# A change to a kernel

A Trainium2 kernel in Tile. Each change is traced through the code before it is run; then its result is given, and at the end why.

## The inputs

From the reference program:

~~~python
D_MODEL = 1024
BATCH = 1
SEQ = 512
DEPTH = 1
HEAD_DIM = 64
NSA_HEADS = 8
NSA_KV = 2
SWA_HEADS = 8
SWA_KV = 1
CMP_STRIDE = 16
CMP_LEN = 2 * CMP_STRIDE
CMP_HIDDEN = 256
SEL_LEN = 64
SEL_TOPN = 16
SEL_LOCAL = 2
NSA_WINDOW = 512
SWA_WINDOW = 128
Q_BLOCK = 128
D_FF = 2816
ROPE_THETA = 10000.0
RMS_EPS = 1e-6
FFN_HALF = 0.5
NEG_INF = -1e30
FORCE = 1e9
NSA_Q_W = NSA_HEADS * HEAD_DIM
NSA_KV_W = NSA_KV * HEAD_DIM
NSA_GATE_W = 3 * NSA_HEADS
SWA_Q_W = SWA_HEADS * HEAD_DIM
SWA_KV_W = SWA_KV * HEAD_DIM
IN_WIDTHS = (NSA_Q_W, NSA_KV_W, NSA_KV_W, NSA_KV_W, NSA_KV_W, NSA_KV_W, NSA_KV_W, NSA_GATE_W,
             SWA_Q_W, SWA_KV_W, SWA_KV_W, D_MODEL, D_MODEL)
kernel_name = 'hybrid_nsa_swa_sink_macaron'
_drawn_inputs = setup_inputs
def setup_inputs(seed: int = 0) -> dict:
    key = jax.random.key(seed)
    ks = jax.random.split(key, 24)
    f32 = jnp.float32
    def w(k, shape, fan_in):
        return jax.random.normal(k, shape, f32) * fan_in ** -0.5
    def gain(k, shape):
        return 1.0 + 0.02 * jax.random.normal(k, shape, f32)
    w_in_width = sum(IN_WIDTHS)
    return {
        'x': jax.random.normal(ks[0], (BATCH, SEQ, D_MODEL), f32),
        'positions': jnp.broadcast_to(jnp.arange(SEQ, dtype=jnp.int32), (BATCH, SEQ)),
        'norm_ffn1': gain(ks[1], (DEPTH, D_MODEL)),
        'ffn1_gate': w(ks[2], (DEPTH, D_MODEL, D_FF), D_MODEL),
        'ffn1_up': w(ks[3], (DEPTH, D_MODEL, D_FF), D_MODEL),
        'ffn1_down': w(ks[4], (DEPTH, D_FF, D_MODEL), D_FF),
        'norm_mix': gain(ks[5], (DEPTH, D_MODEL)),
        'w_in': w(ks[6], (DEPTH, D_MODEL, w_in_width), D_MODEL),
        'cmp_pe_k': 0.1 * jax.random.normal(ks[7], (DEPTH, CMP_LEN, HEAD_DIM), f32),
        'cmp_k_w1': w(ks[8], (DEPTH, CMP_LEN * HEAD_DIM, CMP_HIDDEN), CMP_LEN * HEAD_DIM),
        'cmp_k_w2': w(ks[9], (DEPTH, CMP_HIDDEN, HEAD_DIM), CMP_HIDDEN),
        'cmp_pe_v': 0.1 * jax.random.normal(ks[10], (DEPTH, CMP_LEN, HEAD_DIM), f32),
        'cmp_v_w1': w(ks[11], (DEPTH, CMP_LEN * HEAD_DIM, CMP_HIDDEN), CMP_LEN * HEAD_DIM),
        'cmp_v_w2': w(ks[12], (DEPTH, CMP_HIDDEN, HEAD_DIM), CMP_HIDDEN),
        'swa_sinks': jax.random.normal(ks[13], (DEPTH, SWA_HEADS), f32),
        'w_branch_a': w(ks[14], (DEPTH, NSA_Q_W, D_MODEL), NSA_Q_W),
        'w_branch_b': w(ks[15], (DEPTH, SWA_Q_W, D_MODEL), SWA_Q_W),
        'w_out': w(ks[16], (DEPTH, D_MODEL, D_MODEL), D_MODEL),
        'norm_ffn2': gain(ks[17], (DEPTH, D_MODEL)),
        'ffn2_gate': w(ks[18], (DEPTH, D_MODEL, D_FF), D_MODEL),
        'ffn2_up': w(ks[19], (DEPTH, D_MODEL, D_FF), D_MODEL),
        'ffn2_down': w(ks[20], (DEPTH, D_FF, D_MODEL), D_FF),
        'norm_final': gain(ks[21], (D_MODEL,)),
    }
def setup_inputs(seed=0):
    import zlib
    import numpy as np
    out = dict(_drawn_inputs(seed))
    spreads = {}
    factors = {'norm_ffn1': 6.123,
     'norm_mix': 8.0,
     'cmp_pe_k': 8.0,
     'cmp_pe_v': 21.508,
     'swa_sinks': 64.0,
     'norm_ffn2': 7.318,
     'norm_final': 7.504}
    for name, (base, spread) in spreads.items():
        noise = np.random.default_rng([zlib.crc32(name.encode()), seed]).standard_normal(out[name].shape)
        drawn = base * np.exp(spread * noise) if base else spread * noise
        out[name] = jnp.asarray(drawn.astype(out[name].dtype))
    for name, factor in factors.items():
        out[name] = (out[name] * factor).astype(out[name].dtype)
    return out
~~~

## The kernel

This version passes the check below. Parts that the changes do not touch are left out, as marked.

~~~python
import math
from contextlib import ExitStack
import concourse.bass as bass
import concourse.tile as tile
from concourse import mybir
from concourse._compat import with_exitstack
F32 = mybir.dt.float32
F32R = mybir.dt.float32r
I32 = mybir.dt.int32
AF = mybir.ActivationFunctionType
OP = mybir.AluOpType
AX = mybir.AxisListType
S = 512
D = 1024
KD = D // 128
# ... lines 16 to 31 left out
FOUR_ORDER = 1, 5, 6, 3, 7, 2, 4
LAST_ROWS = 0, 1, 4, 5, 2, 3
LAST_ORDER = 0, 1, 4, 5, 2, 3
# ... lines 35 to 41 left out
    for _ in range(3):
# ... lines 43 to 50 left out
def f32(ap):
    return ap.bitcast(F32)
class Weights:
# ... lines 54 to 58 left out
        self.raw_pool = ctx.enter_context(tc.tile_pool(name="wraw", bufs=self.RAW))
        pool = ctx.enter_context(tc.tile_pool(name="wring", bufs=1))
        self.hi = pool.tile([128, self.SLOTS, 8, 128], F32R, name="whi")
        self.lo = pool.tile([128, self.SLOTS, 8, 128], F32R, name="wlo")
# ... lines 63 to 65 left out
        self.raw = []
# ... lines 67 to 79 left out
        raw, out = {}, {}
# ... lines 81 to 112 left out
            t = (self.raw_pool if n_raw < self.RAW else self.more).tile([128, 8, 128], F32, name="raw")
# ... lines 114 to 116 left out
    def place(self, i):
        s = i % self.SLOTS
        return self.apart[i] if i in self.apart else (self.hi[:, s], self.lo[:, s])
# ... lines 120 to 122 left out
        hi, lo = (w[:, k0:k1] for w in self.place(i))
        engine.tensor_tensor(lo, self.raw[i][:, k0:k1], f32(hi), op=OP.subtract)
    def split(self, i, k0, k1):
        self.high(i, k0, k1)
        self.low(i, k0, k1, self.nc.vector)
    def prep(self, n):
        while self.prepped <= n and self.prepped < len(self.blocks):
            i = self.prepped
            self.load(i + self.RAW + self.more_bufs - 1)
            self.split(i, 0, self.blocks[i][1])
            self.prepped += 1
# ... lines 134 to 143 left out
    def next(self):
        i = self.pos
        self.prep(i + self.AHEAD)
        self.pos += 1
        return self.place(i)
# ... lines 149 to 155 left out
def flat(t):
    return t.rearrange("p a b -> p (a b)")
# ... lines 158 to 209 left out
        self.at, self.count, self.where = [0.0] * n, 0, {}
# ... lines 211 to 215 left out
        self.at[i] = NEVER
    def give(self, key, at):
        self.at[self.where.pop(key)] = at
class Task:
    def __init__(self, us, emit, take, give, rank):
        self.us, self.emit, self.take, self.give, self.rank = us, emit, take, give, rank
        self.left, self.next, self.after, self.ready, self.sources = 0, [], [], 0.0, []
class Schedule:
# ... lines 224 to 229 left out
    def add(self, us, emit, after=(), take=(), give=(), rank=0):
# ... lines 231 to 256 left out
    def run(self):
        ready = [t for t in self.tasks if t.left == 0]
        for _ in self.tasks:
# ... lines 260 to 269 left out
            _, t, e, end = best
# ... lines 271 to 287 left out
def layer(ctx, tc, a, out):
# ... lines 289 to 294 left out
    psum = ctx.enter_context(tc.tile_pool(name="psum", bufs=2, space=bass.MemoryType.PSUM))
    W = Weights(tc, ctx)
    ctx.enter_context(tc.manual_schedule())
    turn = [0]
    def acc(filler=True):
        turn[0] += 1
        return psum.tile([128, 512], F32, name="acc" if filler else ("acc", "o", "s")[turn[0] % 3])
    def tbank(dtype=F32):
        return psum.tile([128, 4, 128], dtype, name="tp")
    def pool(name, bufs=1, side="left"):
        return tc.tile_pool(name=name, bufs=bufs, side=side, reuse_waits="tile")
    def mm(out, lhsT, rhs, start, stop):
        tensor.matmul(out, lhsT, rhs, start=start, stop=stop)
    def split(hi, lo, src):
        scalar.copy(hi, src)
        vector.tensor_tensor(lo, src, f32(hi), op=OP.subtract)
# ... lines 311 to 349 left out
    def half(n, what, kh, f, nf):
# ... lines 351 to 376 left out
    def plan_ffn(n, begun=0, rows=()):
        lo, hi = UNITS.get(n, (0, 0))
        for (f0, f1), tiles in zip(THIRDS, TILES if n == 2 else THIRDS):
# ... lines 380 to 400 left out
            for d in range(KD):
                W.plan(cols(a[f"ffn{n}_down"], D, f0 * 128, f1 - f0, d * 128, 128), f1 - f0)
    def plan_in(c0, n, early=False):
        for c in range(c0, c0 + n, 128):
            W.plan(cols(a["w_in"], WIN, 0, KD, c, 128), KD, early)
# ... lines 406 to 425 left out
    for d in range(KD):
# ... lines 427 to 430 left out
    for d in range(KD):
        W.plan(cols(a["w_out"], D, 0, KD, d * 128, 128), KD)
    plan_ffn(2, rows=[THIRDS[2][0] + j for j in LAST_ROWS])
    uh = main.tile([128, KD, S], F32R, name="uh")
    ul = main.tile([128, KD, S], F32R, name="ul")
    G = main.tile([128, 16, S], F32R, name="G")
    sqacc = main.tile([128, S], F32, name="sqacc")
    r_b = main.tile([128, S], F32, name="r_b")
# ... lines 439 to 444 left out
    gpsimd.affine_select(ident, ones, pattern=[[-1, 128]], compare_op=OP.is_equal, fill=0.0, base=0,
# ... lines 446 to 460 left out
    def build_masks():
        gpsimd.memset(mask_n, 0.0)
        gpsimd.affine_select(mask_n, mask_n, pattern=[[-1, 512]], compare_op=OP.is_ge, fill=BIG, base=384,
                             channel_multiplier=1)
        gpsimd.memset(mask_s, 0.0)
        gpsimd.affine_select(mask_s, mask_s, pattern=[[-1, 256]], compare_op=OP.is_ge, fill=BIG, base=128,
                             channel_multiplier=1)
        gpsimd.affine_select(mask_s, mask_s, pattern=[[1, 256]], compare_op=OP.is_gt, fill=BIG, base=0,
                             channel_multiplier=-1)
        gpsimd.memset(mask_c, 0.0)
        gpsimd.affine_select(mask_c, mask_c, pattern=[[128, 4], [-16, 32]], compare_op=OP.is_ge, fill=BIG,
                             base=-31, channel_multiplier=1)
        gpsimd.affine_select(seen, ones[:, :1], pattern=[[0, 1]], compare_op=OP.is_ge, fill=0.0, base=-31,
# ... lines 474 to 483 left out
    def rope_tables(p, inv, pc):
# ... lines 485 to 492 left out
        def times_rounded(dst, src, by):
            vector.tensor_scalar(dst, src, by, MAGIC, op0=OP.mult, op1=OP.add)
            vector.tensor_scalar(dst, dst, MAGIC, None, op0=OP.subtract)
        def less(dst, f, part, src):
            vector.scalar_tensor_tensor(dst, f, -part, src, op0=OP.mult, op1=OP.add)
        yield
# ... lines 499 to 502 left out
        yield
        for part in TWO_PI_PARTS:
            less(ang, k, part, ang)
        yield
        for part, c in zip(TWO_PI_PARTS, WRAP_PARTS):
# ... lines 508 to 510 left out
            yield
# ... lines 512 to 514 left out
        yield
# ... lines 516 to 523 left out
    def norm_in(d, norm):
        g = gains[:, norm, d:d + 1]
        scalar.activation(uh[:, d], h[:, d], AF.Identity, scale=g)
        vector.scalar_tensor_tensor(ul[:, d], h[:, d], g, f32(uh[:, d]), op0=OP.mult, op1=OP.subtract)
        square(d)
    square_tag = ["z"]
    def square(d):
        if d == 0:
            scalar.activation(sqacc, h[:, d], AF.Square)
        else:
            sq = temp.tile([128, S], F32, name=square_tag[0])
            scalar.activation(sq, h[:, d], AF.Square)
            gpsimd.tensor_tensor(sqacc, sqacc, sq, op=OP.add)
    def norm_col():
        ps = tbank()
        for t in range(4):
            mm(ps[:, 0, t:t + 1], sqacc[:, t * 128:(t + 1) * 128], ones[:, :1], True, True)
        return col_of(ps[:, 0, :4])
    def col_of(sums):
        v = temp.tile([128, 4], F32, name="nv", bufs=1)
        vector.tensor_scalar(v, sums, 1.0 / D, EPS, op0=OP.mult, op1=OP.add)
        y = temp.tile([128, 4], F32, name="ny", bufs=1)
        gpsimd.tensor_tensor(y, v, mhalf, op=OP.pow)
        b = temp.tile([128, 4], F32, name="nb", bufs=1)
# ... lines 548 to 550 left out
        col = temp.tile([128, 4], F32, name="rcol", bufs=1)
        vector.tensor_tensor(col, y, b, op=OP.mult)
        return col
    def norm_rows(col):
        dg = sqacc.rearrange("p (t c) -> p t c", t=4)
        for t in range(4):
            vector.tensor_scalar(dg[:, t], ident, col[:, t:t + 1], None, op0=OP.mult)
        ps = tbank()
        for t in range(4):
            mm(ps[:, t], ones, dg[:, t], True, True)
        scalar.copy(r_b, flat(ps))
# ... lines 562 to 568 stand in the diff
            mm(ps, wl[:, k], xh(k), False, k == n - 1)
    u_in = (lambda k: uh[:, k]), (lambda k: ul[:, k])
    g_in = (lambda k: G[:, k]), (lambda k: G[:, 8 + k])
    def swiglu(pg, pu, j):
        z = temp.tile([128, S], F32, name="z")
        vector.tensor_tensor(z, pg, r_b, op=OP.mult)
        s = temp.tile([128, S], F32, name="s")
        scalar.activation(s, z, AF.Silu)
        t = temp.tile([128, S], F32, name="t")
        vector.tensor_tensor(t, pu, r_b, op=OP.mult)
        g = temp.tile([128, S], F32, name="g")
        vector.tensor_tensor(g, s, t, op=OP.mult)
        split(G[:, j], G[:, 8 + j], g)
    both = {}
    def sums_of_u(n, k):
        g1, g2 = gains[:, n, k:k + 1], gains[:, n, 4 + k:5 + k]
        (h11, h12), (h21, h22) = ((h[:, d, :256], h[:, d, 256:]) for d in (k, 4 + k))
        b, p, q = (temp.tile([128, 2, 256], F32, name=name) for name in "zst")
        scalar.activation(b[:, 0], h12, AF.Identity, scale=g1)
        scalar.activation(b[:, 1], h22, AF.Identity, scale=g2)
        vector.scalar_tensor_tensor(p[:, 0], h11, g1, b[:, 0], op0=OP.mult, op1=OP.subtract)
        vector.tensor_tensor(p[:, 1], b[:, 1], p[:, 0], op=OP.add)
        vector.tensor_tensor(q[:, 0], b[:, 0], b[:, 1], op=OP.subtract)
        vector.scalar_tensor_tensor(q[:, 1], h21, g2, p[:, 1], op0=OP.mult, op1=OP.subtract)
        for i, x in ((0, p), (2, q)):
            split(both["hi"][:, k, i:i + 2], both["lo"][:, k, i:i + 2], x)
# ... lines 595 to 600 left out
    later, owed = [], []
    def settle(todo):
        for x in todo:
            x()
        todo.clear()
    def unit(j):
        banks = {n: psum.tile([128, 2, 256], F32, name=n) for n in ("acc", "o", "s")}
        home = {1: "acc", 2: "acc", 5: "s", 3: "s", 6: "o", 7: "o", 4: "o"}
        r0, r1 = (r_b[:, None, c:c + 256].to_broadcast([128, 2, 256]) for c in (0, 256))
        p = sqacc.rearrange("p (a c) -> p a c", a=2)
        u, w, z, t = (temp.tile([128, 2, 256], F32, name=name) for name in "stzg")
        tt = vector.tensor_tensor
        def gated(s, x, i):
            tt(x, s, x, op=OP.mult)
            hi, lo = (G[:, b:b + 2, i * 256:i * 256 + 256] for b in (j, 8 + j))
            later.append(lambda: scalar.copy(hi, x))
            owed.append(lambda: tt(lo, x, f32(hi), op=OP.subtract))
        def silu(x):
            later.append(lambda: scalar.activation(x, x, AF.Silu))
        for m in PRODUCTS:
            wh, wl = W.next()
            settle(later)
            xh, xl = right(m)
            ps = banks[home[m]]
            new = m in (1, 5, 6)
            for k in range(4):
                for i in range(2):
                    o, n = ps[:, i], 2 * k + i
                    for step, (a_, x) in enumerate(((wh, xh), (wh, xl), (wl, xh))):
                        tensor.matmul(o, a_[:, n], x(k), start=new and n == step == 0, stop=n == 7 and step == 2,
                                      skip_group_check=True)
            if m == 1:
                settle(owed)
# ... lines 634 to 636 left out
            if m == 5:
                tt(w, p, ps, op=OP.subtract)
# ... lines 639 to 644 left out
            if m == 3:
                tt(u, ps, u, op=OP.subtract)
# ... lines 647 to 653 left out
    def ffn(after, begun, side, sums, early):
        norm = {}
        def col():
            norm["col"] = col_of(sums)
        def rows():
            norm_rows(norm["col"])
            for j, b in enumerate(begun):
                swiglu(*b, j)
        lo, hi = UNITS[1]
        adds = unit_sums(1)
        for third, (f0, f1) in enumerate(THIRDS):
            f = f0 + (len(begun) if f0 == 0 else 0)
            while f < f1:
                if lo <= f < hi:
# ... lines 668 to 671 left out
                    if f > lo + 2:
                        next(early, None)
                    continue
                first = f == len(begun)
                pg = acc(False)
                mm3(pg, W.next(), u_in, KD, col if first else None)
                pu = acc(False)
                mm3(pu, W.next(), u_in, KD, rows if first else None)
                swiglu(pg, pu, f - f0)
                f += 1
                if third == 0:
                    if f == 8:
                        sums_of_u(0, 0)
                    next(side, None)
                    for _ in range(6):
                        next(adds, None)
                else:
                    next(early, None)
                    next(side, None)
            settle(later)
            settle(owed)
            for d in range(KD):
                po = acc(False)
                mm3(po, W.next(), g_in, f1 - f0)
                if third == 2 and d < KD - 1:
                    W.prep(W.pos + W.AHEAD)
                vector.scalar_tensor_tensor(h[:, d], po, 0.5, h[:, d], op0=OP.mult, op1=OP.add)
                if third == 0:
                    if d < 3:
                        sums_of_u(0, d + 1)
                    next(side, None)
                if third == 1 and d in (0, 2, 4, 6, 7):
                    next(early, None)
                if third == 2:
                    after(d)
        for g in (adds, side, early):
            for _ in g:
                pass
    hd = tc.dram_tile([KD, 128, S], F32, name="hd")
    with pool("h1") as h_pool, pool("temp1", 2) as temp, pool("tables") as tables, ExitStack() as starting:
        start = starting.enter_context(pool("start"))
        h = h_pool.tile([128, KD, S], F32, name="h")
        x = start.tile([128, 4, D], F32, name="x")
        rows = tables.tile([128, 128], F32, name="rows")
        posi = tables.tile([128, 128], I32, name="posi")
        w_in0 = start.tile([128, KD, 2, 256], F32, name="w_in0")
        nc.scalar.dma_start(rows[0:8], dram(a["norm_ffn1"], 0, [[128, 8], [1, 128]]))
        nc.scalar.dma_start(w_in0[:, 0:1, 0], cols(a["ffn1_gate"], DFF, 0, 1, 0, 256))
        scalar.copy(mhalf[:, 3:4], mhalf[:, 2:3])
        for d0, d1 in ((0, 1), (1, 2), (2, 4), (4, 6), (6, 8)):
            nc.sync.dma_start(x[:, :, d0 * 128:d1 * 128],
                              dram(a["x"], d0 * 128, [[D, 128], [128 * D, 4], [1, (d1 - d0) * 128]]))
            for i, n in enumerate(("ffn1_gate", "ffn1_up")):
# ... lines 725 to 727 left out
        def load_rest():
            for i, n in enumerate(("norm_mix", "norm_ffn2", "norm_final")):
                nc.sync.dma_start(rows[8 * i + 8:8 * i + 16], dram(a[n], 0, [[128, 8], [1, 128]]))
# ... lines 731 to 765 left out
        def begin(pairs, k, parts=range(3)):
# ... lines 767 to 785 left out
        for pairs, d in ((PAIRS[:2], 6), (PAIRS[:2], 7), (PAIRS[2:], 6), (PAIRS[2:], 7)):
# ... lines 787 to 806 left out
            both["hi"], both["lo"] = (sums_pool.tile([128, 4, 4, 256], F32R, name=n) for n in ("bhi", "blo"))
# ... lines 808 to 814 left out
    with ExitStack() as mixing:
        temp = mixing.enter_context(pool("temp2", 2))
# ... lines 817 to 842 left out
        def heads(ps, n=64):
# ... lines 844 to 852 left out
        hi, lo = W.next_pair()
        kcv_ps = [psum.tile([128, 512], F32, name=n)[:, None, :256] for n in "ooss"]
        for k in range(KD):
            for t in range(4):
                o, ts = kcv_ps[t][:, 0], slice(t * 128, t * 128 + 128)
# ... lines 858 to 860 left out
            if k == 3:
                col = norm_col()
# ... lines 863 to 879 left out
        def task(engines, emit, after=(), **kw):
# ... lines 881 to 910 left out
        def take_blocks(n):
            first = pos[0]
# ... lines 913 to 921 left out
        class Bank:
            def get(self, name, dtype=F32, shape=(128, 512)):
                if not hasattr(self, "ps"):
                    self.ps = psum.tile(list(shape), dtype, name=name)
                return self.ps
        def project(done):
            first, hi, lo = take_blocks(2)
            for t0 in (0, 2):
                b = Bank()
                for t in range(2):
                    ts = slice((t0 + t) * 128, (t0 + t) * 128 + 128)
# ... lines 933 to 955 left out
        def rope_tasks(src, t0, nt, nh, key, x, give=()):
# ... lines 957 to 961 left out
            x2 = task(either(us), lambda e: engine[e].tensor_tensor(r.o, r.o, r.b, op=OP.add), (x,), rank=-1)
# ... lines 963 to 1009 left out
        def q_done(slot0, wait=()):
            def done(t0, ps, b, x):
                key = slot0, t0
                r, _, x2 = rope_tasks(lambda: heads(ps()), t0, 2, 4, key, x, [(r_acc, b)])
# ... lines 1014 to 1018 left out
                lo = task(either(0.6), lambda e: engine[e].tensor_tensor(s.ql[..., 64:128], r.o, f32(s.ql[..., 0:64]),
# ... lines 1020 to 1063 left out
        def compress_in(ix):
            out = []
            for g in range(2):
# ... lines 1067 to 1075 left out
                def add(bank=bank, s=s):
# ... lines 1077 to 1079 left out
                    for par in range(2):
                        rows = slice(par * 64, par * 64 + 64)
# ... lines 1082 to 1093 left out
        def compress(ix, r, ins):
            b = Bank()
            first, hi, lo = take_blocks(2)
# ... lines 1097 to 1113 left out
            def sums():
                ps = bank.get("tp", F32, (128, 4, 128))
                for c in range(2):
                    mm(ps[:, c, 0:64], hid[:, c * 128:c * 128 + 128], s2, True, True)
# ... lines 1118 to 1168 left out
        def gate_early(d):
            first, hi, lo = take_blocks(1)
# ... lines 1171 to 1302 left out
        def attend(units):
            s_last = t_last = v_last = None
            for n, u in enumerate(units):
                ring = {2: r_pc, 3: r_pw}.get(u.ty, r_p)
                per = 4 if u.n <= 128 else 2 if u.n <= 256 else 1
                rank = n
                cs = []
                for h0 in range(0, 4, per):
                    hs = list(range(h0, h0 + per))
                    b = Bank()
                    first = h0 == 0
                    def s_emit(u=u, hs=hs, b=b, first=first):
                        if first:
# ... lines 1316 to 1319 left out
                    if first and u.ty < 2:
                        u.order = nsa_count[0]
                        nsa_count[0] += 1
                        after += {0: swa_turns, 1: p_free, 2: kcv_turns}.get(u.order, [])
                    s_last = task(("pe", pe_us), s_emit, after, rank=rank,
                                  take=[(r_s, b)] + ([(ring, u)] if first else []))
# ... lines 1326 to 1336 left out
                    cs.append(x)
                w = 32 if u.ty == 2 else 128
                for kb in range(u.nb):
                    b = Bank()
                    p = Turned()
                    def t_emit(u=u, kb=kb, b=b, w=w):
                        ps = b.get("tp", F32, (128, 4, 128))
                        for hd in range(4):
                            tensor.transpose(ps[:w, hd], u.p[:, hd, kb * w:kb * w + w], ident)
                    t_last = task(("pe", 0.45), t_emit, (t_last, *cs), rank=rank, take=[(r_tp, b)],
                                  give=[(ring, u)] if kb == u.nb - 1 else ())
                    if u.ty == 3 and kb == u.nb - 1:
                        swa_turns.append(t_last)
                    def high(b=b, p=p, w=w):
# ... lines 1351 to 1354 left out
                        scalar.copy(p.hi, flat(b.ps)[:w])
                    def low(b=b, p=p, w=w):
                        vector.tensor_tensor(p.lo, flat(b.ps)[:w], f32(p.hi), op=OP.subtract)
                    hi = task(("act", 0.59), high, (t_last,), rank=rank, take=[(r_pt, p)])
                    lo = task(("dve", 0.69), low, (hi,), rank=rank, give=[(r_tp, b)])
                    def value(u=u, kb=kb, p=p):
                        o = u.o.get("o")
                        if u.ty == 2:
                            mm(o, u.v(kb), p.both, False, True)
                            return
                        mm(o, u.v(kb), p.hi, kb == 0 and u.first, False)
                        mm(o, u.v(kb), p.lo, False, kb == u.nb - 1 and u.last)
                    v_last = task(("pe", 0.23 if u.ty == 2 else 0.455), value, (v_last, lo, *u.v_ready), rank=rank,
                                  give=[(r_pt, p)],
                                  take=[(r_o, u.o)] if kb == 0 and u.first else ())
                if not u.last:
                    continue
                t = Turned()
                def up(u=u, t=t):
                    t.up = att.tile([64, 2, 2, 128], F32, name="up")
                    scalar.copy(t.up.rearrange("p a b c -> p (a b c)"), u.o.ps[64:128])
# ... lines 1376 to 1382 left out
                x = task(("act", 0.41), lambda u=u, t=t: scalar.copy(G[:, u.slot, 0:256], flat(t.o)), (x,), rank=rank)
                task(either(0.37), lambda e, u=u, t=t: engine[e].tensor_tensor(
                    G[:, u.slot, 256:512], flat(t.o), f32(G[:, u.slot, 0:256]), op=OP.subtract), (x,), rank=rank,
# ... lines 1386 to 1390 left out
        W.pos = pos[0]
        W.prepped = pos[0] + 2
# ... lines 1393 to 1398 left out
        h = h_pool.tile([128, KD, S], F32, name="h")
# ... lines 1400 to 1403 left out
        with pool("merge", 2, side="right") as mp:
            mh, ml = (mp.tile([128, KD, S], F32R, name=n, bufs=1) for n in ("mh", "ml"))
            def load_z(d):
                z = mp.tile([128, S], F32, name="z%d" % (d // KD))
# ... lines 1408 to 1411 left out
            for d in range(KD):
                nc.sync.dma_start(h[:, d], hd[d])
                gates_z = [za, zb]
                if d + 1 < KD:
                    za = load_z(d + 1)
                if d not in GB_EARLY:
                    gates_z[1] = mp.tile([128, S], F32, name="z1")
                    ps = acc(False)
                    mm3(ps, W.next(), u_in, KD)
                    vector.tensor_tensor(gates_z[1], ps, r_b, op=OP.mult)
                if d + 1 in GB_EARLY:
                    zb = load_z(KD + d + 1)
                for z, x in zip(gates_z[::-1], (b_in, a_in)):
                    scalar.activation(z, z, AF.Sigmoid)
                    ps = acc(False)
                    mm3(ps.rearrange("p (t c) -> p t c", t=4), W.next(), x, 4)
# ... lines 1428 to 1430 left out
                split(mh[:, d], ml[:, d], y)
            m_in = (lambda k: mh[:, k]), (lambda k: ml[:, k])
            for d in range(KD):
                ps = acc(False)
                mm3(ps, W.next(), m_in, KD)
                vector.tensor_tensor(h[:, d], ps, h[:, d], op=OP.add)
                norm_in(d, 2)
    with pool("temp3", 2) as temp, pool("end") as end:
        o_t = end.tile([128, 4, D], F32, name="o_t")
        base = len(W.blocks) - 6
        left_hi = G.rearrange("p a b -> p (a b)")[:, :7168].rearrange("p (n m c) -> p n m c", n=4, m=7)
        left = {}
        def make_room():
            h_stack.close()
            left["lo"] = h_stack.enter_context(pool("left", side="right")).tile([128, 4, 7, 256], F32R, name="left")
        def make_room_again():
# ... lines 1447 to 1449 left out
            for j in range(2):
                W.apart[base + j] = apart[:, 0, j], apart[:, 1, j]
            left["g_b"] = tail.tile([128, D], F32, name="g_b")
        LEFT = {1: 0, 2: 1, 4: 2, 5: 3, 6: 4, 7: 5, 3: 6}
        def rows_of(j):
            return (G[:, 14], G[:, 15]) if j == 0 else (G[:, j], G[:, 8 + j])
        def gated(pg, pu, j, pairs):
            z = temp.tile([128, S], F32, name="z")
            vector.tensor_tensor(z, pg, r_b, op=OP.mult)
            s = temp.tile([128, S], F32, name="s")
            scalar.activation(s, z, AF.Silu)
            t = temp.tile([128, S], F32, name="t")
            vector.tensor_tensor(t, pu, r_b, op=OP.mult)
            if not pairs:
                g = temp.tile([128, 8, 256], F32, name="g", bufs=1).rearrange("p m c -> p (m c)")[:, :S]
                vector.tensor_tensor(g, s, t, op=OP.mult)
                split(*rows_of(j), g)
                return
            if j % 2 == 0:
                left["g"] = temp.tile([128, 8, 256], F32, name="g", bufs=1)
            g, p = left["g"], j // 2
            o = g[:, 1:3] if j % 2 else g[:, 0:8:7]
            vector.tensor_tensor(o, *(x.rearrange("p (i c) -> p i c", i=2) for x in (s, t)), op=OP.mult)
            if j % 2 == 0:
                return
            if j == 7:
                W.prep(W.pos + 3)
            operands(g, p)
        def operands(g, p):
            hi, lo = left_hi[:, p], left["lo"][:, p]
            vector.tensor_tensor(g[:, 3], g[:, 7], g[:, 2], op=OP.subtract)
            scalar.copy(hi[:, 0:4], g[:, 0:4])
            vector.tensor_tensor(g[:, 4], g[:, 3], g[:, 0], op=OP.subtract)
            vector.tensor_tensor(lo[:, 0:4], g[:, 0:4], f32(hi[:, 0:4]), op=OP.subtract)
            vector.tensor_tensor(g[:, 5], g[:, 0], g[:, 7], op=OP.subtract)
            vector.scalar_tensor_tensor(g[:, 6], g[:, 1], -1.0, g[:, 4], op0=OP.mult, op1=OP.subtract)
            scalar.copy(hi[:, 4:7], g[:, 4:7])
            vector.tensor_tensor(lo[:, 4:7], g[:, 4:7], f32(hi[:, 4:7]), op=OP.subtract)
        tokens = {}
        def sums_of_tokens(f):
            k, second = f // 2, f % 2
            tt, stt = vector.tensor_tensor, vector.scalar_tensor_tensor
            if not second:
                x, y = tokens["a"] = [temp.tile([128, S], F32, name="y") for _ in range(2)]
                for o, d in ((x, k), (y, 4 + k)):
                    tt(o, f32(uh[:, d]), f32(ul[:, d]), op=OP.add)
                p = tokens["p"] = temp.tile([128, 2, 256], F32, name="t")
                tt(p[:, 0], y[:, 256:], x[:, 256:], op=OP.subtract)
                tt(p[:, 1], x[:, :256], x[:, 256:], op=OP.subtract)
            else:
                (x, y), s1 = tokens["a"], tokens["p"][:, 0]
                p = temp.tile([128, 2, 256], F32, name="s")
                stt(p[:, 0], s1, -1.0, x[:, :256], op0=OP.mult, op1=OP.subtract)
                stt(p[:, 1], y[:, :256], -1.0, p[:, 0], op0=OP.mult, op1=OP.subtract)
            split(four_hi[:, k, 2 * second:2 * second + 2], four_lo[:, k, 2 * second:2 * second + 2], p)
# ... lines 1505 to 1511 stand in the diff
            def operand(m, k):
                if m in slot:
                    return four_hi[:, k, slot[m]], four_lo[:, k, slot[m]]
                d, c = {1: (0, 0), 2: (4, 0), 4: (4, 256)}[m]
                return uh[:, d + k, c:c + 256], ul[:, d + k, c:c + 256]
            def gated(o, s, i):
                later.append(lambda: vector.scalar_tensor_tensor(o, o, minus[:, i:i + 1], s, op0=OP.mult, op1=OP.mult))
            for m in FOUR_ORDER:
                new = m in (1, 5, 6)
                if new:
                    banks[home[m]] = [psum.tile([128, S], F32, name=home[m]) for _ in range(2)]
                for kk in range(2):
                    wh, wl = (x.rearrange("p (a b) c -> p a (b c)", a=2) for x in W.next())
                    settle(later)
                    for t in range(2):
                        c, ps = slice(t * 128, t * 128 + 128), banks[home[m]][t]
                        for k in range(2):
                            ah, al = (x[:, c] for x in operand(m, 2 * kk + k))
# ... lines 1530 to 1537 stand in the diff
                    nc.sync.dma_start(left["g_b"], dram(a["norm_final"], 0, [[0, 128], [1, D]]))
                if m in made:
                    x, n = made[m]
                    x += [temp.tile([128, S], F32, name=n) for _ in range(2)]
                for t in range(2):
                    ps = banks[home[m]][t]
                    if m == 1:
                        scalar.copy(p[t], ps)
                    if m == 5:
                        vector.tensor_tensor(w[t], ps, p[t], op=OP.add)
                    if m == 6:
# ... lines 1549 to 1551 left out
                    if m == 7:
                        vector.tensor_tensor(w[t], ps, w[t], op=OP.add)
                    if m == 2:
                        scalar.activation(z[t], ps, AF.Silu, scale=col[:, t:t + 1])
                        gated(u[t], z[t], t)
                    if m == 4:
                        vector.tensor_tensor(p[t], ps, p[t], op=OP.add)
                        scalar.activation(p[t], p[t], AF.Silu, scale=col[:, 2 + t:3 + t])
                        gated(w[t], p[t], 2 + t)
            def turned(parts):
                ps = tbank()
# ... lines 1563 to 1598 stand in the diff
        turns, steps = [], in_ffn2()
        def turn_back():
            if turns:
                turns.pop(0)()
        def down():
            home = {1: "acc", 6: "acc", 7: "acc", 5: "o", 3: "o", 2: "s", 4: "s"}
            gets = {1: ((0, 0, 0.5),), 5: ((0, 1, 0.5), (1, 1, 0.5)), 2: ((0, 0, 0.5),), 6: (), 3: ((0, 1, -0.5),),
                    4: ((1, 0, 0.5),), 7: ()}
            more = {6: ((0, 1, OP.subtract),), 7: ((1, 0, OP.add), (1, 1, OP.subtract))}
            banks = {}
            u = [temp.tile([128, 512], F32, name="y") for _ in range(2)]
            for n, (m, g) in enumerate(STEPS):
                if n == 0:
                    turn_back()
                if n % 3 == 2:
                    next(steps, None)
                if g == 0:
                    banks[m] = [psum.tile([128, 512], F32, name=home[m]) for _ in range(2)]
                wh, wl = (w.rearrange("p (a b) c -> p a (b c)", a=2) for w in W.next())
                for t in range(2):
                    ps, c = banks[m][t], slice(t * 128, t * 128 + 128)
                    for q in range(2):
                        ah, al = (x[:, 2 * g + q, LEFT[m], c] for x in (left_hi, left["lo"]))
                        mm(ps, ah, wh[:, q], g == q == 0, False)
                        mm(ps, al, wh[:, q], False, False)
                        mm(ps, ah, wl[:, q], False, g == q == 1)
# ... lines 1625 to 1628 left out
                    if m in more:
                        vector.scalar_tensor_tensor(u[t], ps, 0.5, u[t], op0=OP.mult, op1=OP.add)
                    for i, k, by in gets[m]:
                        y = o_t[:, 2 * i + t, k * 512:k * 512 + 512]
                        vector.scalar_tensor_tensor(y, ps, by, y, op0=OP.mult, op1=OP.add)
                    for i, k, op in more.get(m, ()):
                        y = o_t[:, 2 * i + t, k * 512:k * 512 + 512]
                        vector.tensor_tensor(y, y, u[t], op=op)
            turn[0] = 0
        def residual(d):
            ps = tbank()
# ... lines 1640 to 1649 stand in the diff
            W.split(base + 3, 0, 8)
            for t in range(4):
                ts = slice(t * 128, t * 128 + 128)
                sums = temp.tile([128, 3], F32, name="sums")
                groups = (0, 512, 1024) if t < 3 else (0, 512, 768, 1024)
# ... lines 1655 to 1668 stand in the diff
                    scalar.activation(sq[:, :c1 - c0], y, AF.Square, accum_out=sums[:, half:half + 1])
                    if half < last:
                        so_far = temp.tile([128, 1], F32, name="first%d" % half)
                        vector.tensor_scalar(so_far, sums[:, half:half + 1], 1.0 / D, first if half else EPS,
                                             op0=OP.mult, op1=OP.add)
                        first = so_far
                        gpsimd.tensor_tensor(y, y, left["g_b"][:, cs], op=OP.mult)
                m, p, b, col = (temp.tile([128, 1], F32, name=n) for n in ("fv", "fy", "fb", "fcol"))
                vector.tensor_scalar(m, sums[:, last:last + 1], 1.0 / D, first, op0=OP.mult, op1=OP.add)
                gpsimd.tensor_tensor(p, m, mhalf[:, 0:1], op=OP.pow)
                vector.scalar_tensor_tensor(b, p, m, p, op0=OP.mult, op1=OP.mult)
                vector.tensor_scalar(b, b, -0.5, 1.5, op0=OP.mult, op1=OP.add)
                vector.tensor_tensor(col, p, b, op=OP.mult)
                o = dram(out, t * 128 * D, [[D, 128], [1, D]])
                scalar.activation(o_t[:, t, 0:512], o_t[:, t, 0:512], AF.Identity, scale=col)
                nc.scalar.dma_start(o[:, 0:512], o_t[:, t, 0:512])
                c0 = groups[last]
                vector.scalar_tensor_tensor(o_t[:, t, c0:D], o_t[:, t, c0:D], col, left["g_b"][:, c0:D], op0=OP.mult,
                                            op1=OP.mult)
                if c0 > 512:
                    nc.sync.dma_start(o[:, c0:D], o_t[:, t, c0:D])
                    vector.tensor_scalar(o_t[:, t, 512:c0], o_t[:, t, 512:c0], col, None, op0=OP.mult)
                    nc.sync.dma_start(o[:, 512:c0], o_t[:, t, 512:c0])
                else:
                    nc.sync.dma_start(o[:, 512:D], o_t[:, t, 512:D])
        last = finish()
        norm = {}
        def col():
            norm["col"] = norm_col()
        def rows():
            norm_rows(norm["col"])
            norm["minus"] = minus = temp.tile([128, 4], F32, name="minus", bufs=1)
            vector.tensor_scalar(minus, norm["col"], -1.0, None, op0=OP.mult)
        def back(n):
            for _ in range(n):
                turn_back()
        for third, (f0, f1) in enumerate(TILES):
            if third == 2:
                make_room_again()
            for f in range(f0, f1):
                if any(x <= f < x + 4 for x in FOURS):
                    if f in FOURS:
                        four(f - THIRDS[third][0], third < 2)
# ... lines 1712 to 1734 stand in the diff
                    gated(pg, pu, f - THIRDS[2][0], False)
                else:
                    gated(pg, pu, f, True)
                    sums_of_tokens(f)
                if f:
                    next(steps, None)
            if third < 2:
                down()
        for _ in last:
            pass
_INS = ["x", "positions", "norm_ffn1", "ffn1_gate", "ffn1_up", "ffn1_down", "norm_mix", "w_in", "cmp_pe_k",
        "cmp_k_w1", "cmp_k_w2", "cmp_pe_v", "cmp_v_w1", "cmp_v_w2", "swa_sinks", "w_branch_a", "w_branch_b",
        "w_out", "norm_ffn2", "ffn2_gate", "ffn2_up", "ffn2_down", "norm_final"]
_OUT = (1, S, D)
# ... lines 1749 to 1764 left out
~~~

## The check

Each version is built for the chip and then run in the instruction-level simulator with its race detector on. The run must end, and the outputs must be finite and agree with the reference within bounds. A version can fail by a data race, a semaphore race, a deadlock, NaN or inf, wrong values, a read of memory that it has not written, or a refusal by the build. The simulator fills memory that was never written with NaN and refuses most reads of bytes that still belong to an earlier tile. Tile gives a tile its slot at its first write; tiles of one tag take their slots in the order in which the code first writes them, while other ready work may be reordered; a deadlock over slots is found when the kernel is built.

## Change 1, to the kernel above

~~~diff
--- before.py
+++ after.py
@@ -562,7 +562,9 @@
     def mm3(ps, w, x, n, amid=None):
         (wh, wl), (xh, xl) = w, x
         for k in range(n):
-            if amid is not None and k == n * 3 // 4:
+            if isinstance(amid, dict):
+                amid.get(k, int)()
+            elif amid is not None and k == n * 3 // 4:
                 amid()
             mm(ps, wh[:, k], xh(k), k == 0, False)
             mm(ps, wh[:, k], xl(k), False, False)
@@ -1505,7 +1507,7 @@
         def four(j, pairs):
             home = {1: "acc", 2: "acc", 5: "s", 3: "s", 6: "o", 7: "o", 4: "o"}
             slot = {5: 0, 7: 1, 6: 2, 3: 3}
-            p, u, w, z = [], [], [], []
+            p, u, w, z, back_rows = [], [], [], [], []
             made = {1: (p, "z"), 5: (w, "t"), 6: (u, "s"), 2: (z, "y")}
             col, minus = norm["col"], norm["minus"]
             banks = {}
@@ -1530,8 +1532,10 @@
                             for step, (x, y) in enumerate(((ah, wh), (al, wh), (ah, wl))):
                                 tensor.matmul(ps, x, y[:, k], start=new and kk == k == step == 0,
                                               stop=kk == k == 1 and step == 2, skip_group_check=True)
-                    if m == 1 and kk == 1 or m == 5:
+                    if m in FOUR_ORDER[:3]:
                         turn_back()
+                    if m == 4 and kk == 1 and not pairs:
+                        W.prep(base + 1)
                 if m == 3:
                     next(steps, None)
                 if m == 3 and not pairs:
@@ -1563,36 +1567,40 @@
                 for i, (x, n) in enumerate(parts):
                     tensor.transpose(ps[:, i], x[:, n * 128:n * 128 + 128], ident)
                 return ps
-            def pair_rows(x, first):
+            def rows_back(x, to):
                 banks = [turned([(x[t], 2 * q + n) for n in range(2) for t in range(2)]) for q in range(2)]
                 for q, ps in enumerate(banks):
-                    scalar.copy(x[q], flat(ps))
-                if first:
-                    for q, ps in enumerate(banks):
-                        hi, lo = (y[:, j // 2 + q, 0:2] for y in (left_hi, left["lo"]))
-                        scalar.copy(flat(hi), x[q])
-                        vector.tensor_tensor(flat(lo), x[q], f32(flat(hi)), op=OP.subtract)
-            def operands_of(q):
-                hi, lo = left_hi[:, j // 2 + q], left["lo"][:, j // 2 + q]
+                    scalar.copy(to[q], flat(ps))
+            def operands_in(q, a, b, x):
+                hi, lo = (flat(y[:, j // 2 + q, a:b]) for y in (left_hi, left["lo"]))
+                scalar.copy(hi, x)
+                vector.tensor_tensor(lo, x, f32(hi), op=OP.subtract)
+            def first_rows():
+                rows_back(u, u)
+                for q in range(2):
+                    operands_in(q, 0, 2, u[q])
+            def second_rows():
+                back_rows.extend(temp.tile([128, S], F32, name="y") for _ in range(2))
+                rows_back(w, back_rows)
+                back_rows.append(temp.tile([128, 8, 256], F32, name="g", bufs=1))
+            def sums(q):
                 a11, a12 = u[q][:, :256], u[q][:, 256:]
-                a21, a22 = w[q][:, :256], w[q][:, 256:]
-                g = temp.tile([128, 8, 256], F32, name="g", bufs=1)
-                vector.tensor_tensor(g[:, 3], a21, a22, op=OP.subtract)
-                vector.tensor_tensor(g[:, 5], a11, a21, op=OP.subtract)
-                vector.tensor_tensor(g[:, 4], g[:, 3], a11, op=OP.subtract)
-                vector.scalar_tensor_tensor(g[:, 6], a12, -1.0, g[:, 4], op0=OP.mult, op1=OP.subtract)
-                scalar.copy(hi[:, 2], a22)
-                scalar.copy(hi[:, 3:7], g[:, 3:7])
-                vector.tensor_tensor(lo[:, 2], a22, f32(hi[:, 2]), op=OP.subtract)
-                vector.tensor_tensor(lo[:, 3:7], g[:, 3:7], f32(hi[:, 3:7]), op=OP.subtract)
+                a21, a22 = back_rows[q][:, :256], back_rows[q][:, 256:]
+                g = back_rows[2][:, 4 * q:4 * q + 4]
+                vector.tensor_tensor(g[:, 0], a21, a22, op=OP.subtract)
+                vector.tensor_tensor(g[:, 2], a11, a21, op=OP.subtract)
+                vector.tensor_tensor(g[:, 1], g[:, 0], a11, op=OP.subtract)
+                vector.scalar_tensor_tensor(g[:, 3], a12, -1.0, g[:, 1], op0=OP.mult, op1=OP.subtract)
+                operands_in(q, 2, 3, a22)
+            def parts_of_sums(q):
+                operands_in(q, 3, 7, flat(back_rows[2][:, 4 * q:4 * q + 4]))
             def whole(n):
                 ps = turned([(x, n) for x in (*u, *w)])
                 split(*rows_of(j + n), flat(ps))
             if pairs:
-                pair_rows(u, True)
-                turns.append(lambda: pair_rows(w, False))
+                turns.extend((first_rows, second_rows))
                 for q in range(2):
-                    turns.append(lambda q=q: operands_of(q))
+                    turns.extend((lambda q=q: sums(q), lambda q=q: parts_of_sums(q)))
             else:
                 for n in range(4):
                     turns.append(lambda n=n: whole(n))
@@ -1640,10 +1648,18 @@
             for t in range(4):
                 tensor.transpose(ps[:, t], h[:, d, t * 128:(t + 1) * 128], ident)
             scalar.copy(o_t[:, :, d * 128:(d + 1) * 128], ps)
+        def products(ps, ts, cs, terms):
+            for n in terms:
+                b = LAST_ORDER[n]
+                j = LAST_ROWS[b]
+                wh, wl = (w.rearrange("p k c -> p (k c)")[:, cs] for w in W.place(base + b))
+                gh, gl = (x[:, ts] for x in rows_of(j))
+                mm(ps, gh, wh, n == 0, False)
+                mm(ps, gl, wh, False, False)
+                mm(ps, gh, wl, False, n == 5)
+        groups_ps = []
         def finish():
-            W.prep(base + 1)
             W.load(base + 5)
-            yield
             for j in (4, 5, 2):
                 W.split(base + j, 0, 8)
             yield
@@ -1655,14 +1671,12 @@
                 last = len(groups) - 2
                 for half, (c0, c1) in enumerate(zip(groups, groups[1:])):
                     cs = slice(c0, c1)
-                    ps = acc(False)[:, :c1 - c0]
-                    for n, b in enumerate(LAST_ORDER):
-                        j = LAST_ROWS[b]
-                        wh, wl = (w.rearrange("p k c -> p (k c)")[:, cs] for w in W.place(base + b))
-                        gh, gl = (x[:, ts] for x in rows_of(j))
-                        mm(ps, gh, wh, n == 0, False)
-                        mm(ps, gl, wh, False, False)
-                        mm(ps, gh, wl, False, n == 5)
+                    ps = groups_ps.pop(0) if groups_ps else acc(False)[:, :c1 - c0]
+                    if t == half == 0:
+                        groups_ps.append(acc(False)[:, :512])
+                        products(ps, ts, slice(0, 512), range(5))
+                        products(groups_ps[0], ts, slice(512, 1024), range(5))
+                    products(ps, ts, cs, (5,) if t == 0 else range(6))
                     y = o_t[:, t, cs]
                     vector.scalar_tensor_tensor(y, ps, 0.5, y, op0=OP.mult, op1=OP.add)
                     sq = temp.tile([128, 512], F32, name="z")
@@ -1712,23 +1726,20 @@
                         next(steps, None)
                         turn[0] = 2
                     continue
-                if third == 2:
-                    settle(later)
-                    next(last)
                 pg = acc(False)
                 wp = W.next()
                 settle(later)
-                mm3(pg, wp, u_in, KD, col if f == 0 else None)
-                back(third)
+                mm3(pg, wp, u_in, KD, col if f == 0 else {2: turn_back, 6: turn_back} if third == 1 else None)
+                if third == 2:
+                    back(2)
+                    next(last)
                 pu = acc(False)
-                mm3(pu, W.next(), u_in, KD, rows if f == 0 else (lambda: back(third)) if third else None)
+                mm3(pu, W.next(), u_in, KD, rows if f == 0 else {2: turn_back, 6: turn_back} if third else None)
                 if f < 2:
                     for d in range(4 * f, 4 * f + 4):
                         residual(d)
                 if f == 1:
                     make_room()
-                if third == 2:
-                    next(last)
                 if third < 2 and f + 1 == f1:
                     W.prep(W.pos + 2)
                 if third:
~~~

### Trace

1. The hunks in order.
   - `mm3`: `amid` may be a dict from k to a call.
   - `four` head: new list `back_rows`.
   - `four` matmul loop: `turn_back()` for m in 1, 5, 6 at both kk; `W.prep(base + 1)` at m == 4, kk == 1, not pairs.
   - Turn functions: `first_rows`, `second_rows`, `sums(q)` and `parts_of_sums(q)` replace `pair_rows` and `operands_of`. They touch tags "s", "t", "y", "g" (bufs=1), "tp", and `left_hi` / `left["lo"]`. A pairs four now queues six turns, where it queued three.
   - `products` and `groups_ps`: the last products start for both halves of t = 0. `finish` loses the prep and one yield.
   - Tile loop: different numbers and places for `turn_back` and `next(last)`.

2. Which tiles run where. `sums_of_tokens(f)` with k = f // 2 over four k's, and `if j == 7` in `gated`, make third 0 eight plain tiles, 0 to 7. `gated(pg, pu, f - THIRDS[2][0], False)` is used in third 1 as well, and `rows_of(0)` is the spare pair G[:, 14], G[:, 15]. Third 1 is therefore two fours (8, 12) and the plain tile 16, with j = 0. Six `LAST_ROWS` leave third 2 a four at 17 (rows 1 to 4) and plain tile 21. The old two yields against two `next(last)` calls also fit one plain tile in third 2. The constants themselves are left out.

3. `mm3` with a dict: n = KD = 8, so keys 2 and 6 each fire once; the other k call `int()`, which is harmless. `col` and `rows` are functions and take the elif branch.

4. `finish` now has one yield. Tile 21 makes one `next(last)`, and `for _ in last` runs the rest. No StopIteration arises.

5. Does `next(last)` before the second matmul group overwrite its weights? It splits base+4, base+5 and base+2 before block base-1 is read. SLOTS is left out. Four ring blocks (base+2 to base+5) must coexist, so SLOTS is at least 4. With 4, base-1 shares its slot only with base+3, which is split after the yield, and base+2 shares with base-2, whose matmuls are already emitted. With 5 or 6 there would be a clobber. The late split of base+3 fits 4, but the number is not printed, so this stays a minor risk.

6. `W.prep(base + 1)` in the last four: it comes after the matmuls of block base-3, and `make_room_again` has already filled `W.apart`. The blocks base-2 and base-1 go to the ring, base and base+1 to the apart tile. `while self.prepped <= n` keeps a later call from repeating them.

7. `products` for t = 0: `ps` takes terms 0 to 4, `groups_ps[0]` takes terms 0 to 4, then `ps` takes term 5. Half 1 pops the other bank and adds term 5. Start occurs at n == 0 and stop at n == 5 in each bank. After `turn[0] = 2` the tags are acc (pg), o (pu), s, acc, within two slots each. Term 5 uses row 5, which `gated` wrote for tile 21, and block base+3, just split. This part is sound.

8. Turns of the first pairs four (tile 8) during tile 12's four. The queue is first_rows, second_rows, sums(0), parts(0), sums(1), parts(1). Pops come at m = 1 (two), m = 5 (two), m = 6 (two), so all six are gone. The new `u` (tag "s") is first written after m = 6's kk loop, when the old `u[1]` has been read by sums(1). The new `w` (tag "t") comes after m = 5, and the old `w` was read at m = 1. The "y" tiles of `back_rows` are done before `z` at m = 2. The single "g" tile has no rival here. This four is clean.

9. Turns of tile 12's four, during tile 16. The group for pg pops two at k = 2 and 6: first_rows and second_rows. The group for pu pops two: sums(0) and parts(0). Then `gated(pg, pu, 0, False)` runs. Then `down()` pops once, at `if n == 0: turn_back()`: sums(1). That is five pops for six turns. The old count was 1 + 1 + 1 for three.

10. What happens to the "g" slot in that order? `second_rows` makes `back_rows[2]` as `temp.tile([128, 8, 256], F32, name="g", bufs=1)`. Its first write is in sums(0), `vector.tensor_tensor(g[:, 0], a21, a22, ...)`, so it takes the only slot. `gated` then makes another: `g = temp.tile([128, 8, 256], F32, name="g", bufs=1)`, written by `vector.tensor_tensor(g, s, t, op=OP.mult)`. Afterwards, in `down`, sums(1) writes `back_rows[2][:, 4:8]`, and parts(1) reads it later still.

11. The first "g" can be released only after all its accesses, sums(1)'s vector writes included. The write in `gated` needs that release, yet it stands ahead of sums(1) in the vector stream, and `tc.manual_schedule()` is entered for the layer. The vector engine's queue is strict FIFO by the Trainium skill's TensorE page. So the `gated` write waits for instructions behind it on its own queue: a cycle. In the old code `operands_of` made a fresh "g" for each q and finished it within one call, so tile 16's "g" fell between two complete lifetimes.

12. Could another placement break the cycle? Only if both remaining turns ran before `gated`. Between pu's group and `gated` the printed lines hold residuals (f < 2), `make_room` (f == 1) and a `W.prep` for `third < 2 and f + 1 == f1`; none pops a turn.

13. The leftover parts(1): `down()` would read `left_hi[:, 3, 3:7]` and the same part of `left["lo"]` before parts(1) writes them, leaving third 0's operands in the sum. That would be finite wrong values. Its pop would land in tile 17's four, after `make_room_again`, whose body is partly left out. This needs a kernel that builds and runs past tile 16.

14. Tile 21: `back(2)` plus keys 2 and 6 pop all four `whole(n)`, so rows 1 to 4 exist before terms 1 to 4 in `products`.

15. Ranking. The "g" cycle is certain on every schedule and would be found when slots are assigned at build, before any value is computed. The missing sixth pop would give wrong values only afterwards. The forecast is a deadlock over the single "g" slot between `back_rows[2]` and the tile in `gated` of tile 16.

Verdict before the run: it deadlocks (chance of passing: 4 in 100).

### Result

The version deadlocked.

~~~text
DeadlockException: Deadlock detected!
Tile g_8952 (needed by I-8953, InstTensorTensor from kernel.py::1467) is waiting for a slot of tag 'g' (without tag= or offset=, a tile's tag is its name) of pool 'temp3' (bufs=1); all of that tag's slots are held by g_8898.
Tile raw_8999 (needed by I-9000, InstDMACopy from kernel.py::115) is waiting for a slot of tag 'raw' (without tag= or offset=, a tile's tag is its name) of pool 'wraw' (bufs=4); all of that tag's slots are held by raw_8844, raw_8906, raw_8942, raw_8981.
If the tiles on a line above must be live at the same time, raise bufs= for their tag or give some of them another tag.
  line 1772, in kernel: with tile.TileContext(nc) as tc:
~~~

## Trying a fix

Steps 9 to 12 found it: `g_8952`, written by I-8953 at line 1467 in `gated`, wants the one 'g' slot of 'temp3' that `g_8898`, `back_rows[2]`, keeps for `sums(1)` and `parts_of_sums(1)`. The raw line is likely a consequence. Six pops must precede `gated`.

~~~diff
--- before.py
+++ after.py
@@ -1730,10 +1730,10 @@
                 wp = W.next()
                 settle(later)
-                mm3(pg, wp, u_in, KD, col if f == 0 else {2: turn_back, 6: turn_back} if third == 1 else None)
+                mm3(pg, wp, u_in, KD, col if f == 0 else dict.fromkeys((2, 4, 6), turn_back) if third == 1 else None)
                 if third == 2:
                     back(2)
                     next(last)
                 pu = acc(False)
-                mm3(pu, W.next(), u_in, KD, rows if f == 0 else {2: turn_back, 6: turn_back} if third else None)
+                mm3(pu, W.next(), u_in, KD, rows if f == 0 else dict.fromkeys((2, 4, 6), turn_back) if third else None)
                 if f < 2:
                     for d in range(4 * f, 4 * f + 4):
~~~

Tile 16 now pops three turns in each group, so `parts_of_sums(1)` is emitted before `gated` makes its "g" and before `down` reads the operands. The later pop in `down` finds an empty list, as does the extra one in tile 21, whose four `whole` turns still all run. No tile is added. The risks are the early splits of base+4 and base+5, which rest on the unprinted SLOTS, and a raw-slot fault that the first one hid. Chance of passing: 82 in 100.

The patched version passed the check.

The run confirms that popping all six turns before `gated` of tile 16 clears the deadlock, and no raw-slot fault appeared; the patched version was not run on a chip. The patch cures the fault. It gives up leaving a turn for `down`. "Six pops must precede `gated`" holds only while the "g" of `gated` and `back_rows[2]` share one slot. The two changed lines were not run apart. The forecast left open the unprinted SLOTS.

## Why change 1 failed

The message names the waiting tile and the holder, and the code gives the order. A tile of a bufs=1 tag holds the only slot until its last access, and the vector engine keeps to program order here, so the write in `gated` waits for work behind it on its own queue. Before the change, `operands_of` made and finished its own "g" within one call, so the one in `gated` fell between complete lifetimes.

On a chip. The build stops while the instructions are being ordered, so no program exists and nothing reaches a chip.

The trace in hindsight. Steps 9 to 11 decided it. The missing sixth pop of step 13 was masked by the build stop, so its wrong values were never run; the patched version does not have it, since `parts_of_sums(1)` is emitted before `down` reads the operands. The doubt of step 5 is settled for the simulator only: the patched version keeps `next(last)` before the second matmul group. Steps 2 and 5 rested on left-out constants (the tile lists and SLOTS).

To carry over. When deferred work is split into smaller turns that share one bufs=1 tile, list every pop between its first write and last read, and check that no other tile of that tag is first written there where the remaining pops must wait behind that write, and that all turns run before the results are read.
